# A change to a kernel

A Trainium2 kernel in Tile for eight cores. Each change is traced through the code before it is run; then its result is given, and at the end why.

## The inputs

From the reference program:

~~~python
D_MODEL = 1024
BATCH = 1
SEQ = 256
DEPTH = 2
CHUNK = 64
PLE_DIM = 256
N_MIXERS = 2
N_LAYERS_A = (DEPTH + 1) // 2
N_LAYERS_B = DEPTH // 2
EPS = 1e-6
GMLP_BLOCK = 128
GMLP_DIM = 2 * D_MODEL
GMLP_GROUPS = 8
GMLP_GROUP_DIM = GMLP_DIM // GMLP_GROUPS
MLSTM_INNER = 2 * D_MODEL
MLSTM_HEADS = 8
MLSTM_HEAD_DIM = MLSTM_INNER // MLSTM_HEADS
MLSTM_CONV = 4
QKV_BLOCK = 4
QKV_NBLK = MLSTM_INNER // QKV_BLOCK
D_FF = 2816
N_EXPERTS = 8
TOP_K = 2
kernel_name = 'hybrid_gmlp_mlstm_moe_streaming'
~~~

The reference program's inputs, by name, type and shape, before any split over the cores:

~~~text
x: bfloat16 [1, 256, 1024]
p: bfloat16 [2, 1, 256, 256]
norm_mix: bfloat16 [2, 1024]
norm_ffn: bfloat16 [2, 1024]
norm_ple: bfloat16 [2, 1024]
norm_final: bfloat16 [1024]
ga_w_in: bfloat16 [1, 1024, 4096]
ga_ln_g: bfloat16 [1, 2048]
ga_ln_b: bfloat16 [1, 2048]
ga_w_s: bfloat16 [1, 8, 128, 128]
ga_b_s: bfloat16 [1, 8, 128]
ga_w_out: bfloat16 [1, 2048, 1024]
mb_w_in: bfloat16 [1, 1024, 4096]
mb_conv_w: bfloat16 [1, 4, 2048]
mb_conv_b: bfloat16 [1, 2048]
mb_wq: bfloat16 [1, 512, 4, 4]
mb_wk: bfloat16 [1, 512, 4, 4]
mb_wv: bfloat16 [1, 512, 4, 4]
mb_w_gate: bfloat16 [1, 6144, 16]
mb_b_gate: bfloat16 [1, 16]
mb_norm_g: bfloat16 [1, 2048]
mb_skip: bfloat16 [1, 2048]
mb_w_out: bfloat16 [1, 2048, 1024]
fd_w_gate: bfloat16 [1, 1024, 2816]
fd_w_up: bfloat16 [1, 1024, 2816]
fd_w_down: bfloat16 [1, 2816, 1024]
fe_router: bfloat16 [1, 1024, 8]
fe_w_gate: bfloat16 [1, 8, 1024, 2816]
fe_w_up: bfloat16 [1, 8, 1024, 2816]
fe_w_down: bfloat16 [1, 8, 2816, 1024]
ple_w_proj: bfloat16 [2, 256, 1024]
ple_w_gate: bfloat16 [2, 1024, 1024]
~~~

## The kernel

This version passes the check below. Parts that the changes do not touch are left out, as marked.

~~~python
import concourse.bass as bass
from concourse import mybir
C8 = ("core_a", "core_b", "hbm")
GROUPS = [list(range(8))]
BF = mybir.dt.bfloat16
F32 = mybir.dt.float32
I32 = mybir.dt.int32
ALU = mybir.AluOpType
ACT = mybir.ActivationFunctionType
AX = mybir.AxisListType
EPS = 1e-6
CAP = 128
PBYTES = 46 * 1024
REGIONS = {
    "a": "x_tok h_tok x_oc vg uT ctb vh gT gt1 lbf bsf onf rsw lbr bsr ws wT aT sg0 sg1 vst vsr t1_0 t1_1",
    "b": "zc zt sxT xcT qT kT va xmT gpart grecv fe zer Bc ar Mr mrow W PT hn oT o1 gs sgx",
    "c": "x5g e5 embg x6g th6 s6 hs y esg0 esg1 eat0 eat1 xgf htb hb hrt sel selw swT rtf x5t x6 iota lgr ext osel osw oyb oat osg oswT",
}
def input_shard_spec():
    return {
        "norm_ffn": (None, C8),
        "norm_ple": (None, C8),
# ... lines 23 to 46 left out
def kernel(tc, ins, outs):
    nc = tc.nc
    V, A, P, T, S = nc.vector, nc.scalar, nc.gpsimd, nc.tensor, nc.sync
    out = outs[0]
    from contextlib import ExitStack
    with ExitStack() as st:
# ... lines 53 to 55 left out
        pp = st.enter_context(tc.psum_pool(name="pp", bufs=8))
        def ps(shape, dt=F32):
            return pp.tile(shape, dt, name="ps", tag="ps")
        slots, cursor = {}, {"p": 0, "a": 0, "b": 0, "c": 0}
        region = {n: r for r, names in REGIONS.items() for n in names.split()}
        def sbt(shape, dt, name, tag=None):
            size = 2 if dt == BF else 4
            for d in shape[1:]:
                size *= d
            size = (size + 31) // 32 * 32
            key = tag or name
            if key not in slots:
                r = region.get(key, "p")
                slots[key] = (cursor[r] + (0 if r == "p" else PBYTES), size)
                cursor[r] += size
                assert r != "p" or cursor[r] <= PBYTES, cursor
            off, cap = slots[key]
            assert size <= cap, name
            return sb.tile(shape, dt, name=name, offset=off)
        def wtile(shape, off, name):
            return wp.tile(shape, BF, name=name, offset=off)
        pend = []
        def load(o, i):
            d = S.dma_start(out=o, in_=i)
            for g in pend:
                tc.add_manual_dep(
                    d.ins, g.ins.name,
                    mybir.DependencyInfo(mybir.DependencyClass.Sync, mybir.DependencyReason.DATA), reason="pace")
            return d
        def gate(inst):
            pend.clear()
            pend.append(inst)
# ... lines 88 to 108 left out
        ones = sbt([128, 128], BF, "ones")
# ... lines 110 to 112 left out
        ident = sbt([128, 128], BF, "ident")
        P.memset(ident[:], 0.0)
        P.affine_select(out=ident[:], in_=ident[:], pattern=[[-1, 128]], compare_op=ALU.not_equal,
                        fill=1.0, base=0, channel_multiplier=1)
        warm = sbt([128, 1], F32, "warm")
        def preload(func):
            A.activation(out=warm[:], in_=epst[:], func=func)
        def busy_pe(n):
            wps = ps([128, 512])
            for _ in range(n):
                T.matmul(wps[:], lhsT=ones[:], rhs=wsrc[:], start=True, stop=True)
        preload(ACT.Sqrt)
        busy_pe(5)
        ws = sbt([128, 128], BF, "ws")
        P.dma_start(out=ws[:], in_=ins["ga_w_s"][0, 0])
        bsr = sbt([1, 128], BF, "bsr")
        P.dma_start(out=bsr[:], in_=ins["ga_b_s"][0])
        lbr = sbt([1, 256], BF, "lbr")
        P.dma_start(out=lbr[:], in_=ins["ga_ln_b"][:, :])
        big = sbt([128, 8, 8], BF, "big")
        P.memset(big[:], 0.0)
        P.affine_select(out=big[:], in_=big[:], pattern=[[1, 8], [-1, 8]], compare_op=ALU.not_equal, fill=1.0, base=0,
                        channel_multiplier=0)
        oh = sbt([128, 8], BF, "oh")
        S.dma_start(out=oh[:], in_=big[:].rearrange("p r e -> p (r e)")[:, bass.ds(pid * 8, 8)])
        identf = sbt([128, 128], F32, "identf")
        P.tensor_copy(identf[:], ident[:])
        prB = sbt([21, 128], BF, "prB")
        NF, NP, NM1, CW, CB, NG, SK, LG = 0, 2, 4, 5, 13, 15, 17, 19
# ... lines 142 to 151 left out
        S.dma_start(out=prB[NM1:NM1 + 1], in_=ins["norm_mix"][1:2, bass.ds(pid * 128, 128)])
        def load_fd():
            load(fdg[:], ins["fd_w_gate"][0].rearrange("(c p) f -> p c f", p=128))
            load(fdu[:], ins["fd_w_up"][0].rearrange("(c p) f -> p c f", p=128))
        def load_fdd():
            load(fdd[:, 0:2, :], ins["fd_w_down"][0, 0:256, :].rearrange("(c p) f -> p c f", p=128))
        pw = [wtile([128, 8, 128], 41984 + l * 2560, f"pw{l}") for l in range(2)]
        pj = [wtile([128, 2, 128], 41984 + l * 2560 + 2048, f"pj{l}") for l in range(2)]
        p_tok = sbt([128, 2, 2, 256], BF, "p_tok")
        def load_ple(l):
            if l == 0:
                load(p_tok[:], ins["p"].rearrange("l o (b t) f -> t (l o b) f", b=2).rearrange("t (l b) f -> t l b f", l=2))
            load(pj[l][:], ins["ple_w_proj"][l].rearrange("(c p) f -> p c f", p=128))
            load(pw[l][:], ins["ple_w_gate"][l].rearrange("(c p) f -> p c f", p=128))
        wgt = sbt([128, 3, 2, 16], BF, "wgt")
        min_ = wtile([128, 8, 2, 256], 29696, "min_")
        mout = wtile([128, 2, 1024], 37888, "mout")
        def load_mlstm():
            wgv = ins["mb_w_gate"][0].rearrange("(k r) g -> k r g", k=3)
            for k in range(3):
                load(wgt[:, k], wgv[k, bass.ds(pid * 256, 256), :].rearrange("(c p) g -> p c g", p=128))
            mv = ins["mb_w_in"][0].rearrange("(c p) f -> p c f", p=128)
            for xz in range(2):
                load(min_[:, :, xz, :], mv[:, :, bass.ds(pid * 256 + xz * 2048, 256)])
            load(mout[:], ins["mb_w_out"][0].rearrange("(c p) f -> p c f", p=128))
        NCH, NA = 11, 7
        eg_v = ins["fe_w_gate"][0, 0].rearrange("(c p) f -> p c f", p=128)
        eu_v = ins["fe_w_up"][0, 0].rearrange("(c p) f -> p c f", p=128)
        ed_v = ins["fe_w_down"][0, 0].rearrange("(m p) f -> p m f", p=128)
        chunks = {}
        issued = [0]
        def load_piece(n):
            for _ in range(n):
                k = issued[0]
                if k == 6 * NCH:
                    return
                issued[0] += 1
                j, i = divmod(k, 6)
                off = 47104 + j * 12288 if j < NA else (j - NA) * 12288 if j < NA + 3 else 47104 + (j - NA - 3) * 12288
                c = chunks.setdefault(j, [])
                i, q = divmod(i, 2)
                if q == 0:
                    c.append(wtile([128, 8, 256], off + 4096 * i, f"e{i}_{j}") if i < 2 else wtile([128, 2, 1024], off + 8192, f"ed{j}"))
                if i < 2:
                    load(c[i][:, 4 * q:4 * q + 4, :], (eg_v, eu_v)[i][:, 4 * q:4 * q + 4, j * 256:(j + 1) * 256])
                else:
                    load(c[i][:, q, :], ed_v[:, 2 * j + q, :])
        def rsqrt(o, i, scale=1.0, bias=None):
            A.activation(out=o, in_=i, func=ACT.Sqrt, scale=scale, bias=epst[:] if bias is None else bias)
            V.reciprocal(o, o)
        nt = sbt([128, 4], I32, "nt")
        na = sbt([128, 4], F32, "na")
        nb = sbt([128, 4], F32, "nb")
        def newton_rsqrt(y, v, n):
            t, a, b = nt[:, 0:n], na[:, 0:n], nb[:, 0:n]
            V.tensor_scalar(out=t, in0=v.bitcast(I32), scalar1=1, scalar2=None, op0=ALU.logical_shift_right)
            V.tensor_scalar(out=y.bitcast(I32), in0=t, scalar1=-1.0, scalar2=1597463007.0, op0=ALU.mult, op1=ALU.add)
            for _ in range(2):
                V.tensor_tensor(out=a, in0=y, in1=y, op=ALU.mult)
                V.scalar_tensor_tensor(out=b, in0=a, scalar=-0.5, in1=v, op0=ALU.mult, op1=ALU.mult)
                V.scalar_tensor_tensor(out=y, in0=b, scalar=1.5, in1=y, op0=ALU.add, op1=ALU.mult)
        HB = [slice(0, 128), slice(128, 256)]
        class Norm:
            def __init__(self, gcol, name, smul=1.0, early=None, busy=2):
                self.gcol, self.smul, self.early, self.busy = gcol, smul, early, busy
                self.xg = sbt([128, 256], BF, "xg")
                self.sq = sbt([128, 256], BF, "sq")
                self.sp = sbt([128, 2], F32, "sp")
                self.x = sbt([128, 256], F32, name, tag="x" + str(int(name[1]) % 2))
                self.hr = sbt([128, 8, 256], BF, "hr", tag="hT2" if int(name[1]) % 2 else "hT")
                self.sr = sbt([128, 8, 2], F32, "sr")
                self.outs = [self.hr, self.sr]
                self.nsem = 3
            def half(self, cc, sems, b, xr):
                h = HB[b]
                V.tensor_scalar(out=self.xg[:, h], in0=xr[b][:], scalar1=self.gcol, scalar2=None, op0=ALU.mult)
                A.activation(out=self.sq[:, h], in_=xr[b][:], func=ACT.Square)
                cc.remote_dma_broadcast_einops(self.hr[:, :, h], self.xg[:, h], remote_sem=sems[b], repeat="R p t -> S p R t")
            def finish(self, cc, sems, xr, fill):
                s_ps = ps([128, 2])
                for b in range(2):
# ... lines 233 to 246 left out
                return w
        def extra_part(extra, q, b):
            po = ps([128, 4, 128])
            if extra is not None:
                T.matmul(po[:], lhsT=ident[:], rhs=extra[:, 4 * q:4 * q + 4, HB[b]], start=True, stop=False)
            return po
        def project_pre(x, extra=None):
            pos = {}
            if extra is not None:
                for q in range(2):
                    pos[q, 0] = extra_part(extra, q, 0)
            xr = [ps([128, 128]) for _ in range(2)]
            for b in range(2):
                T.matmul(xr[b][:], lhsT=identf[:], rhs=x[:, HB[b]], start=True, stop=False)
            return xr, pos
        def project(w, a, x, nxt, fill=None, fill2=None, busy=3, after=None, extra=None, pre=None):
            send = sbt([128, 8, 256], BF, "send")
            recv = sbt([128, 8, 256], BF, "recv")
            xr, pos = pre or project_pre(x)
            n = len(w)
            with tc.collective(replica_groups=GROUPS, shared_outs=[recv[:]] + [o[:] for o in nxt.outs], sems=2 + nxt.nsem) as cc:
                for b in range(2):
                    ab = a(b)
                    for q in range(2):
                        po = pos.get((q, b))
                        if po is None:
                            po = extra_part(extra, q, b)
                        for m in range(4):
                            for k in range(n):
                                T.matmul(po[:, m], lhsT=w[k][:, (4 * q + m) * 128:(4 * q + m + 1) * 128], rhs=ab[k],
                                         start=k == 0 and extra is None, stop=k == n - 1 and (extra is None or m == 3))
                        o = send[:, 4 * q:4 * q + 4, HB[b]]
                        if q:
                            sent = A.activation(out=o, in_=po[:], func=ACT.Copy)
                        else:
                            V.tensor_copy(o, po[:])
                    cc.remote_dma_broadcast_einops(recv[:, :, HB[b]], send[:, :, HB[b]], remote_sem=cc.sems[b],
                                                   rearrange="R p S t -> S p R t")
                busy_pe(busy)
                if fill:
                    fill()
                cc.wait_inc(cc.sems[0], 16, acquire=[recv[:, :, HB[0]]])
                cc.wait_inc(cc.sems[1], 16, acquire=[recv[:, :, HB[1]]])
                if after:
                    gate(sent)
                    after()
                for b in range(2):
                    for r in range(8):
                        T.matmul(xr[b][:], lhsT=ident[:], rhs=recv[:, r, HB[b]], start=False, stop=r == 7)
                    nxt.half(cc, cc.sems[2:], b, xr)
                    if b == 0:
                        busy_pe(1)
                return nxt.finish(cc, cc.sems[2:], xr, fill2)
        def rstd_of(sr, act=None):
            v = sbt([128, 2], F32, "rv")
            V.tensor_reduce(out=v[:], in_=sr[:].rearrange("p r b -> p b r"), axis=AX.X, op=ALU.add)
            r = sbt([128, 2], F32, "rstd")
            if act is None:
                newton_rsqrt(r[:], v[:], 2)
            else:
                A.activation(out=r[:], in_=v[:], func=ACT.Sqrt)
                preload(act)
                V.reciprocal(r[:], r[:])
            return r
        def row_of(r, eng=None):
            r_ps = ps([128, 256])
            for b in range(2):
                T.matmul(r_ps[:, b * 128:(b + 1) * 128], lhsT=r[:, b:b + 1].broadcast_to([128, 128]), rhs=identf[:], start=True, stop=True)
            row = sbt([128, 256], F32, "row")
            if eng is None:
                A.activation(out=row[:], in_=r_ps[:], func=ACT.Copy)
            else:
                V.tensor_copy(row[:], r_ps[:])
            return row
# ... lines 321 to 385 left out
        def col(i):
            return pb[:, i:i + 1]
# ... lines 388 to 397 left out
        V.tensor_scalar(out=vrv[:], in0=mv2[:, :, 1], scalar1=EPS, scalar2=None, op0=ALU.add)
        V.tensor_tensor(out=uT[:, 0], in0=u_ps[0][:], in1=row0[:], op=ALU.mult)
# ... lines 400 to 421 left out
        def bdm(i, ct):
            return bd[:, i, ct].rearrange("p n j -> p (n j)")
# ... lines 424 to 428 left out
        def dg_prep():
            for j in range(4):
                for ct in range(2):
                    V.tensor_scalar(out=dg[:, j, ct], in0=ident[:], scalar1=col(CW + 2 * j + ct), scalar2=None, op0=ALU.mult)
        def gate_prep():
            for i in range(3):
                t_ps = ps([128, 2, 128], BF)
                for ct in range(2):
                    T.transpose(t_ps[:, ct], bdm(i, ct), ident[:])
                A.activation(out=bdT[:, 2 * i:2 * i + 2], in_=t_ps[:], func=ACT.Copy)
        def gate_mul():
            G_ps = ps([128, 2, 2, 16])
            for ct in range(2):
                T.matmul(G_ps[:, 0, ct], lhsT=bdT[:, 0 + ct], rhs=wgt[:, 0, ct], start=True, stop=False)
                T.matmul(G_ps[:, 0, ct], lhsT=bdT[:, 2 + ct], rhs=wgt[:, 1, ct], start=False, stop=True)
                T.matmul(G_ps[:, 1, ct], lhsT=bdT[:, 4 + ct], rhs=wgt[:, 2, ct], start=True, stop=True)
            A.activation(out=Gw[:], in_=G_ps[:], func=ACT.Copy)
# ... lines 446 to 449 left out
        FT = [(0, 128), (128, 128), (256, 96)]
        gps = {}
        ple_ps = [[], []]
        def ple_mm(l, hr, b):
            g_ps = ps([128, 128])
            ple_ps[l].append(g_ps)
            for k in range(8):
                T.matmul(g_ps[:], lhsT=hr[:, k, HB[b]], rhs=pw[l][:, k], start=k == 0, stop=k == 7)
        def ffn_early(hr):
            for i in range(2):
                gps[i, 0] = ps([128, 256])
                for k in range(8):
                    T.matmul(gps[i, 0][:, HB[0]], lhsT=(fdg, fdu)[i][:, k, 0:128], rhs=hr[:, k, HB[0]], start=k == 0, stop=k == 7)
# ... lines 463 to 466 left out
        gfr = sbt([1, 128], BF, "gfr")
        P.dma_start(out=gfr[:], in_=ins["norm_final"].rearrange("(o f) -> o f", o=1))
# ... lines 469 to 472 left out
        P.dma_start(out=bgc[:], in_=ins["mb_b_gate"].rearrange("o g -> g o"))
        rtb = sbt([128, 8], BF, "rtb")
        P.dma_start(out=rtb[:], in_=ins["fe_router"][0])
        blk = sbt([128, 32], BF, "blk")
        P.memset(blk[:], 1.0)
        P.affine_select(out=blk[:], in_=blk[:], pattern=[[-4, 32]], compare_op=ALU.is_ge, fill=0.0, base=0,
                        channel_multiplier=1)
        P.affine_select(out=blk[:], in_=blk[:], pattern=[[4, 32]], compare_op=ALU.is_ge, fill=0.0, base=3,
                        channel_multiplier=-1)
        cmask = sbt([128, 256], F32, "cmask")
        P.memset(cmask[:], 0.0)
        P.affine_select(out=cmask[:], in_=cmask[:], pattern=[[1, 256]], compare_op=ALU.is_ge, fill=-1e30, base=0,
                        channel_multiplier=-1)
# ... lines 486 to 490 left out
        P.tensor_scalar(out=bq[:], in0=bd[:, 0].rearrange("p c n j -> p c (n j)"), scalar1=1.0 / 16, scalar2=None, op0=ALU.mult)
        P.tensor_scalar(out=hng[:], in0=pb[:, NG:NG + 2], scalar1=0.5, scalar2=None, op0=ALU.mult)
        P.tensor_scalar(out=hsk[:], in0=pb[:, SK:SK + 2], scalar1=0.5, scalar2=None, op0=ALU.mult)
        P.memset(xmT[:, :, 0:4], 0.0)
        P.memset(va[:, :, 256:257], 1.0)
        P.tensor_scalar(out=b8[:], in0=bgc[:], scalar1=0.125, scalar2=None, op0=ALU.mult)
# ... lines 497 to 500 left out
        FT = [(0, 128), (128, 128), (256, 96)]
        aT = sbt([128, 3, 256], BF, "aT")
        emb = []
        pT = sbt([128, 2, 2, 256], BF, "pT")
        def emb_t(l):
            for c in range(2):
                pt2 = ps([128, 2, 128], BF)
                for b in range(2):
                    T.transpose(pt2[:, b], p_tok[:, l, b, c * 128:(c + 1) * 128], ident[:])
                A.activation(out=pT[:, l, c].rearrange("p (b t) -> p b t", b=2), in_=pt2[:], func=ACT.Copy)
        def emb_e(l):
            e_ps = ps([128, 2, 128])
            for b in range(2):
                for k in range(2):
                    T.matmul(e_ps[:, b], lhsT=pT[:, l, k, b * 128:(b + 1) * 128], rhs=pj[l][:, k], start=k == 0, stop=k == 1)
            e = sbt([128, 2, 128], F32, f"emb{l}")
            A.activation(out=e[:], in_=e_ps[:], func=ACT.Copy, scale=0.5)
            emb.append(e)
        def ffn_mm(i, m, h):
            f0, fn = FT[m]
            if (i, m) not in gps:
                gps[i, m] = ps([128, 256])
            for k in range(8):
                T.matmul(gps[i, m][0:fn, h], lhsT=(fdg, fdu)[i][:, k, f0:f0 + fn], rhs=hr[:, k, h], start=k == 0, stop=k == 7)
        sgs = {}
        def ffn_gate(m):
            fn = FT[m][1]
            t1 = sbt([128, 256], F32, f"t1_{m}", tag=("t1_0", "t1_1", "gt1")[m])
            V.tensor_tensor(out=t1[0:fn], in0=gps[0, m][0:fn], in1=row[0:fn], op=ALU.mult)
            sg = sgs[m] = sbt([128, 256], F32, f"sg{m}", tag=("sg0", "sg1", "vg")[m])
            A.activation(out=sg[0:fn], in_=t1[0:fn], func=ACT.Silu)
        def ffn_rows(m):
            fn = FT[m][1]
            V.tensor_tensor(out=sgs[m][0:fn], in0=sgs[m][0:fn], in1=row[0:fn], op=ALU.mult)
        def ffn_out(m, h=slice(0, 256)):
            fn = FT[m][1]
            V.tensor_tensor(out=aT[0:fn, m, h], in0=sgs[m][0:fn, h], in1=gps[1, m][0:fn, h], op=ALU.mult)
# ... lines 538 to 540 left out
        ALLT = slice(0, 256)
# ... lines 542 to 583 left out
        def lstm_early(hr):
            for ct in range(2):
                m_pss.append(ps([128, 256]))
                m_part(hr, ct, 0)
        def m_part(hr, ct, b):
            for k in range(8):
                T.matmul(m_pss[ct][:, HB[b]], lhsT=min_[:, k, 0, ct * 128:(ct + 1) * 128], rhs=hr[:, k, HB[b]], start=k == 0, stop=k == 7)
# ... lines 591 to 595 left out
            def use3(b, t2):
                T.matmul(x_ps[b][:], lhsT=t2, rhs=ident[:], start=False, stop=True)
                n3.half(cc, cc.sems, b, x_ps)
# ... lines 599 to 609 left out
        def z_proj(ct, ks=range(8)):
            for k in ks:
                T.matmul(z_pss[ct][:], lhsT=min_[:, k, 1, ct * 128:(ct + 1) * 128], rhs=hr[:, k, :], start=k == 0, stop=k == 7)
# ... lines 613 to 625 left out
        for j in range(2):
            v_ps = ps([128, 256])
            vv.append(v_ps)
            for ct in range(2):
                T.matmul(v_ps[:, ct * 128:(ct + 1) * 128], lhsT=xmT[:, ct, 4 + j * 128:4 + (j + 1) * 128], rhs=bdm(2, ct),
                         start=True, stop=True)
        for ct in range(2):
            T.matmul(ga_ps[:], lhsT=Gw[:, 0, ct], rhs=xcT[:, ct], start=False, stop=ct == 1)
        gpart = sbt([16, 256], F32, "gpart")
        w = V.tensor_scalar(out=gpart[:], in0=ga_ps[:], scalar1=b8[:], scalar2=None, op0=ALU.add)
        grecv = sbt([8, 2, 256], F32, "grecv")
        with tc.collective(replica_groups=GROUPS, shared_outs=[grecv[:]], sems=1) as cc:
            inc = cc.remote_dma_broadcast_einops(grecv[:], gpart[:], remote_sem=cc.sems[0], rearrange="R (g S) f -> S R g f")
            cc.wait_inc(cc.sems[0], inc, acquire=[grecv[:]])
        gate(w)
        load_ple(1)
        load_piece(12)
        qT = sbt([128, 2, 256], BF, "qT")
        kT = sbt([128, 2, 256], BF, "kT")
        for ct in range(2):
            q_ps = ps([128, 2, 256])
            T.matmul(q_ps[:, 0], lhsT=bq[:, ct], rhs=xcT[:, ct], start=True, stop=True)
            T.matmul(q_ps[:, 1], lhsT=bdm(1, ct), rhs=xcT[:, ct], start=True, stop=True)
            A.activation(out=qT[:, ct], in_=q_ps[:, 0], func=ACT.Copy)
            V.tensor_copy(kT[:, ct], q_ps[:, 1])
        preload(ACT.Softplus)
        z_proj(0, range(4))
        busy_pe(2)
        for j in range(2):
            V.tensor_copy(va[:, j, 0:256], vv[j][:])
        gg = [ps([128, 256]) for _ in range(2)]
        for g in (1, 0):
            T.matmul(gg[g][:], lhsT=onesf[0:8, :], rhs=grecv[:, g], start=True, stop=True)
        sT = [ps([128, 256]) for _ in range(2)]
        for j in range(2):
# ... lines 661 to 671 left out
        V.tensor_tensor_scan(out=Bc[:], data0=fe[:], data1=zer[:], initial=0.0, op0=ALU.add, op1=ALU.add)
        ar = sbt([128, 256], F32, "ar")
        V.tensor_tensor(out=ar[:], in0=gg[0][:], in1=Bc[:], op=ALU.add)
        Mr = sbt([128, 256], F32, "Mr")
        V.tensor_tensor_scan(out=Mr[:], data0=ar[:], data1=zer[:], initial=0.0, op0=ALU.max, op1=ALU.max)
# ... lines 677 to 685 left out
        P.tensor_tensor(out=mrow[:], in0=Mr[0:1], in1=Bc[0:1], op=ALU.subtract)
        P.tensor_tensor(out=zt[:, 0], in0=zc[:, 0], in1=row[:], op=ALU.mult)
        busy_pe(4)
        PT = sbt([128, 2, 256], BF, "PT")
        W = sbt([128, 2, 256], F32, "W")
# ... lines 691 to 693 left out
        V.tensor_tensor(out=zt[:, 1], in0=z_pss[1][:], in1=row[:], op=ALU.mult)
# ... lines 695 to 707 left out
        def skip_term(ct):
            V.scalar_tensor_tensor(out=sgx[:, ct], in0=zt[:, ct], scalar=1.0, in1=sxT[:, ct], op0=ALU.add, op1=ALU.mult)
# ... lines 710 to 723 left out
        V.scalar_tensor_tensor(out=den[:], in0=qn_ps[:], scalar=-1.0, in1=acol[:, 2:4], op0=ALU.mult, op1=ALU.max)
        V.bn_aggr(out=nmv[:, 0], in_=nst[:, 0])
        V.tensor_tensor(out=den[:], in0=den[:], in1=qn_ps[:], op=ALU.max)
        V.bn_aggr(out=nmv[:, 1], in_=nst[:, 1])
        V.scalar_tensor_tensor(out=den[:], in0=den[:], scalar=EPS, in1=den[:], op0=ALU.mult, op1=ALU.mult)
        V.tensor_tensor(out=den[:], in0=den[:], in1=nmv[:, :, 1], op=ALU.add)
# ... lines 730 to 736 left out
        V.scalar_tensor_tensor(out=nmd[:], in0=nmv[:, 1, 0:1], scalar=-1.0, in1=den[:, 1:2], op0=ALU.mult, op1=ALU.mult)
        V.tensor_scalar(out=hn[:, 0], in0=n_ps[0][:], scalar1=nmv[:, 0, 0:1], scalar2=den[:, 0:1], op0=ALU.subtract, op1=ALU.mult)
        A.activation(out=hn[:, 1], in_=n_ps[1][:], func=ACT.Identity, scale=den[:, 1:2], bias=nmd[:])
        for i in range(2):
            hT_ps = ps([128, 2, 128], BF)
            for ct in range(2):
                T.transpose(hT_ps[:, ct], hn[:, i, ct * 128:(ct + 1) * 128], ident[:])
            V.tensor_tensor(out=o1[:, :, HB[i]], in0=hT_ps[:], in1=gs[:, :, HB[i]], op=ALU.mult)
            V.tensor_tensor(out=oT[:, :, HB[i]], in0=o1[:, :, HB[i]], in1=sgx[:, :, HB[i]], op=ALU.add)
        triu = sbt([128, 128], BF, "triu")
        P.affine_select(out=triu[:], in_=ones[:], pattern=[[1, 128]], compare_op=ALU.is_gt, fill=0.0, base=0,
                        channel_multiplier=-1)
        ext = sbt([128, 8, 256], BF, "ext")
        P.memset(ext[:], 0.0)
        iota = sbt([128, CAP], F32, "iota")
        P.iota(iota[:], pattern=[[1, CAP]], base=0, channel_multiplier=0, allow_small_or_imprecise_dtypes=True)
        rtf = sbt([128, 8], F32, "rtf")
        P.tensor_copy(rtf[:], rtb[:])
        x4 = sbt([128, 256], F32, "x4", tag="x0")
        hrt = sbt([128, 8, 2, 128], BF, "hrt")
        lgr = sbt([128, 8, 18], F32, "lgr")
        class Route:
            outs, nsem = [lgr, hrt], 3
            def __init__(self):
                self.xgf = sbt([128, 256], F32, "xgf")
                self.hb = sbt([128, 256], BF, "hb")
                self.sq = sbt([128, 256], BF, "sq")
                self.htb = sbt([128, 2, 128], BF, "htb")
                self.lgp = sbt([128, 18], F32, "lgp")
            def half(self, cc, sems, b, xr):
                h = HB[b]
                V.tensor_scalar(out=self.xgf[:, h], in0=xr[b][:], scalar1=col(NF + 1), scalar2=None, op0=ALU.mult)
                A.activation(out=self.sq[:, h], in_=xr[b][:], func=ACT.Square)
                A.activation(out=self.hb[:, h], in_=xr[b][:], func=ACT.Copy, scale=col(NF + 1))
            def finish(self, cc, sems, xr, fill):
                ht_ps = [ps([128, 128], BF) for _ in range(2)]
                lg_ps = ps([128, 9, 2])
                for b in range(2):
                    T.matmul(lg_ps[:, 0:8, b], lhsT=self.xgf[:, HB[b]], rhs=rtf[:], start=True, stop=True)
                for b in range(2):
                    T.matmul(lg_ps[:, 8:9, b], lhsT=self.sq[:, HB[b]], rhs=ones[:, 0:1], start=True, stop=True)
                w = V.tensor_copy(self.lgp[:].rearrange("p (e b) -> p e b", b=2), lg_ps[:])
                cc.remote_dma_broadcast_einops(lgr[:], self.lgp[:], remote_sem=sems[0], repeat="R p f -> S p R f")
                for b in range(2):
                    T.transpose(ht_ps[b][:], self.hb[:, HB[b]], ident[:])
                    V.tensor_copy(self.htb[:, b], ht_ps[b][:])
                cc.remote_dma_broadcast_einops(hrt[:], self.htb[:], remote_sem=sems[1], repeat="R p b f -> S p R b f")
                for b in range(2):
                    A.activation(out=x4[:, HB[b]], in_=xr[b][:], func=ACT.Copy)
                busy_pe(6)
                cc.wait_inc(sems[0], 16, acquire=[lgr[:]])
                cc.wait_inc(sems[1], 16, acquire=[hrt[:]])
                return w
        w = project([mout[:, 0], mout[:, 1]], lambda b: [oT[:, ct, HB[b]] for ct in range(2)], x3, Route(),
                    after=lambda: load_piece(2))
        gate(w)
        load_piece(100)
        ls = sbt([128, 9, 2], F32, "ls")
        V.tensor_reduce(out=ls[:].rearrange("p e b -> p (e b)"), in_=lgr[:].rearrange("p r f -> p f r"), axis=AX.X, op=ALU.add)
# ... lines 796 to 799 left out
        lo8 = sbt([128, 8, 2], F32, "lo8")
        V.tensor_tensor(out=lo8[:], in0=ls[:, 0:8, :], in1=oh[:].unsqueeze(2).broadcast_to([128, 8, 2]), op=ALU.mult)
        lo = sbt([128, 2], F32, "lo")
        for b in range(2):
            V.max(out=top[:, b], in_=ls[:, 0:8, b])
        V.tensor_reduce(out=lo[:], in_=lo8[:].rearrange("p e b -> p b e"), axis=AX.X, op=ALU.add)
        mkf = sbt([128, 2], F32, "mkf")
        mk = sbt([128, 2], BF, "mk")
        V.tensor_tensor(out=mk[:], in0=lo[:], in1=top[:, :, 1], op=ALU.is_ge)
        V.tensor_tensor(out=mkf[:], in0=lo[:], in1=top[:, :, 1], op=ALU.is_ge)
        mkr = sbt([128, 2], F32, "mkr")
        V.reciprocal(r4[:], r4[:])
        V.tensor_tensor(out=mkr[:], in0=mkf[:], in1=r4[:], op=ALU.mult)
        rk_ps = ps([128, 2])
        cn_ps = ps([128, 1])
        T.matmul(rk_ps[:, 0:1], lhsT=triu[:], rhs=mk[:, 0:1], start=True, stop=True)
        T.matmul(rk_ps[:, 1:2], lhsT=triu[:], rhs=mk[:, 1:2], start=True, stop=False)
        T.matmul(rk_ps[:, 1:2], lhsT=ones[:], rhs=mk[:, 0:1], start=False, stop=True)
        rk = sbt([128, 2], F32, "rk")
        for b in range(2):
            T.matmul(cn_ps[:], lhsT=ones[:], rhs=mk[:, b:b + 1], start=b == 0, stop=b == 1)
        busy_pe(2)
        V.tensor_copy(rk[:], rk_ps[:])
        cni = sbt([128, 1], I32, "cni")
        V.tensor_copy(cni[:], cn_ps[:])
        selb = sbt([128, 2, CAP], BF, "sel")
        for b in range(2):
            V.tensor_scalar(out=selb[:, b], in0=iota[:], scalar1=rk[:, b:b + 1], scalar2=mkr[:, b:b + 1], op0=ALU.is_equal, op1=ALU.mult)
        count = nc.values_load(cni[0:1, 0:1], min_val=0, max_val=256)
        hs = sbt([128, 8, CAP], BF, "hs")
        for q in range(4):
            hs_ps = ps([128, 2, CAP])
            for c in range(2):
                for b in range(2):
                    T.matmul(hs_ps[:, c], lhsT=hrt[:, q * 2 + c, b], rhs=selb[:, b], start=b == 0, stop=b == 1)
            if q % 2:
                A.activation(out=hs[:, q * 2:q * 2 + 2], in_=hs_ps[:], func=ACT.Copy)
            else:
                V.tensor_copy(hs[:, q * 2:q * 2 + 2], hs_ps[:])
        tt = sbt([128, 2], F32, "tt")
        def combine():
            V.tensor_tensor(out=tt[:], in0=top[:, :, 0], in1=top[:, :, 1], op=ALU.add)
            V.scalar_tensor_tensor(out=tt[:], in0=lo[:], scalar=2.0, in1=tt[:], op0=ALU.mult, op1=ALU.subtract)
            V.tensor_tensor(out=tt[:], in0=tt[:], in1=r4[:], op=ALU.mult)
            A.activation(out=tt[:], in_=tt[:], func=ACT.Tanh, scale=0.5)
            V.tensor_scalar(out=tt[:], in0=tt[:], scalar1=0.5, scalar2=0.5, op0=ALU.mult, op1=ALU.add)
            V.tensor_tensor(out=tt[:], in0=tt[:], in1=mkf[:], op=ALU.mult)
        with tc.If(count > CAP):
            combine()
            ork = sbt([128, 2], F32, "ork")
            osel = sbt([128, 2, CAP], BF, "osel")
            osw = sbt([128, 2, CAP], BF, "osw")
            oswT = sbt([CAP, 2, 128], BF, "oswT")
            ohs = sbt([128, 8, CAP], BF, "ohs", tag="send")
            V.tensor_scalar(out=ork[:], in0=rk[:], scalar1=-float(CAP), scalar2=None, op0=ALU.add)
            o_ps = ps([CAP, 2, 128], BF)
            for b in range(2):
                V.tensor_scalar(out=osel[:, b], in0=iota[:], scalar1=ork[:, b:b + 1], scalar2=mkr[:, b:b + 1], op0=ALU.is_equal, op1=ALU.mult)
                V.tensor_scalar(out=osw[:, b], in0=iota[:], scalar1=ork[:, b:b + 1], scalar2=tt[:, b:b + 1], op0=ALU.is_equal, op1=ALU.mult)
                T.transpose(o_ps[:, b], osw[:, b], ident[:])
            V.tensor_copy(oswT[:], o_ps[:])
            for q in range(2):
                g_ps = ps([128, 4, CAP])
                for c in range(4):
                    for b in range(2):
                        T.matmul(g_ps[:, c], lhsT=hrt[:, q * 4 + c, b], rhs=osel[:, b], start=b == 0, stop=b == 1)
                V.tensor_copy(ohs[:, q * 4:q * 4 + 4], g_ps[:])
            oy = sbt([CAP, 1024], F32, "oy", tag="hT")
            V.memset(oy[:], 0.0)
            ow = sbt([128, 2, 8, 128], BF, "ow", tag="recv")
            od = sbt([128, 1024], BF, "od", tag="xd")
            with tc.For_i(0, 22) as i:
                S.dma_start(out=ow[:, 0], in_=eg_v[:, :, bass.ds(i * 128, 128)])
                S.dma_start(out=ow[:, 1], in_=eu_v[:, :, bass.ds(i * 128, 128)])
                S.dma_start(out=od[:], in_=ins["fe_w_down"][0, 0][bass.ds(i * 128, 128), :])
                o2 = ps([128, 2, CAP])
                for u in range(2):
                    for k in range(8):
                        T.matmul(o2[:, u], lhsT=ow[:, u, k], rhs=ohs[:, k], start=k == 0, stop=k == 7)
                osg = sbt([128, CAP], F32, "osg")
                A.activation(out=osg[:], in_=o2[:, 0], func=ACT.Silu)
                oat = sbt([128, CAP], BF, "oat")
                V.tensor_tensor(out=oat[:], in0=osg[:], in1=o2[:, 1], op=ALU.mult)
                for q in range(2):
                    o_y = ps([CAP, 512])
                    T.matmul(o_y[:], lhsT=oat[:], rhs=od[:, q * 512:(q + 1) * 512], start=True, stop=True)
                    V.tensor_tensor(out=oy[:, q * 512:(q + 1) * 512], in0=oy[:, q * 512:(q + 1) * 512], in1=o_y[:], op=ALU.add)
            oyb = sbt([CAP, 1024], BF, "oyb")
            V.tensor_copy(oyb[:], oy[:])
            for m in range(8):
                e_ps = ps([128, 2, 128])
                T.matmul(e_ps[:], lhsT=oyb[:, m * 128:(m + 1) * 128], rhs=oswT[:], start=True, stop=True)
                V.tensor_copy(ext[:, m].rearrange("p (b t) -> p b t", b=2), e_ps[:])
        YC = [(c * 256, 256) for c in range(4)]
        y_ps = [ps([CAP, n]) for _, n in YC]
        ats = []
        def down(j):
            for hh, (c0, cn) in enumerate(YC):
                for m in range(2):
                    T.matmul(y_ps[hh][:], lhsT=ats[j][:, m], rhs=chunks[j][2][:, m, c0:c0 + cn],
                             start=j == 0 and m == 0, stop=j == NCH - 1 and m == 1)
        for j in range(NCH):
            g, u, d = chunks[j]
            gu = ps([128, 4, CAP])
            for i, wt in enumerate((g, u)):
                for m in range(2):
                    for k in range(8):
                        T.matmul(gu[:, i * 2 + m], lhsT=wt[:, k, m * 128:(m + 1) * 128], rhs=hs[:, k], start=k == 0, stop=k == 7)
            if j > 0:
                down(j - 1)
            if j == 1:
                combine()
                selw = sbt([128, 2, CAP], BF, "selw")
                swT = sbt([CAP, 256], BF, "swT")
                sw_ps = ps([CAP, 2, 128], BF)
                for b in range(2):
                    V.tensor_scalar(out=selw[:, b], in0=iota[:], scalar1=rk[:, b:b + 1], scalar2=tt[:, b:b + 1], op0=ALU.is_equal, op1=ALU.mult)
                    T.transpose(sw_ps[:, b], selw[:, b], ident[:])
                V.tensor_copy(swT[:].rearrange("p (b t) -> p b t", b=2), sw_ps[:])
                emb_t(1)
            if j == 2:
                emb_e(1)
                gf_ps = ps([128, 128])
                T.matmul(gf_ps[:], lhsT=ones[0:1, :], rhs=gfr[:], start=True, stop=True)
                gfb = sbt([128, 128], F32, "gfb")
                V.tensor_copy(gfb[:], gf_ps[:])
                embg = sbt([128, 2, 128], F32, "embg")
                P.tensor_tensor(out=embg[:], in0=emb[1][:], in1=gfb[:].unsqueeze(1).broadcast_to([128, 2, 128]), op=ALU.mult)
            sg = sbt([128, 2, CAP], F32, f"esg{j % 2}")
            A.activation(out=sg[:], in_=gu[:, 0:2], func=ACT.Silu)
            at = sbt([128, 2, CAP], BF, f"eat{j % 2}")
            V.tensor_tensor(out=at[:], in0=sg[:], in1=gu[:, 2:4], op=ALU.mult)
            ats.append(at)
        pre = project_pre(x4, ext)
        down(NCH - 1)
        y = sbt([CAP, 1024], BF, "y")
        V.tensor_copy(y[:, 0:256], y_ps[0][:])
        A.activation(out=y[:, 256:512], in_=y_ps[1][:], func=ACT.Copy)
        V.tensor_copy(y[:, 512:768], y_ps[2][:])
        A.activation(out=y[:, 768:], in_=y_ps[3][:], func=ACT.Copy)
        n5 = Norm(col(NP + 1), "x5", 4.0, early=lambda hr: ple_mm(1, hr, 0))
        x5t = sbt([128, 2, 128], F32, "x5t")
        x5g = sbt([128, 2, 128], F32, "x5g")
        def turn5():
            x5_ps = ps([128, 2, 128])
            for b in range(2):
                T.matmul(x5_ps[:, b], lhsT=n5.x[:, HB[b]], rhs=identf[:], start=True, stop=True)
            A.activation(out=x5t[:], in_=x5_ps[:], func=ACT.Copy)
            P.tensor_tensor(out=x5g[:], in0=x5t[:], in1=gfb[:].unsqueeze(1).broadcast_to([128, 2, 128]), op=ALU.mult)
        project([y[:]], lambda b: [swT[:, HB[b]]], x4, n5, extra=ext, pre=pre, fill2=turn5)
        hr, sr, x5 = n5.hr, n5.sr, n5.x
        x6 = sbt([128, 2, 128], F32, "x6")
        x6g = sbt([128, 2, 128], BF, "x6g")
        s6 = sbt([128, 2], F32, "s6")
        th6 = sbt([128, 2, 128], F32, "th6")
        yr = sbt([128, 8, 2, 128], BF, "hrt")
        s6r = sbt([128, 8, 2], F32, "s6r")
        with tc.collective(replica_groups=GROUPS, shared_outs=[yr[:], s6r[:]], sems=3) as cc:
            def use6(b, t2):
                V.tensor_tensor(out=x6g[:, b], in0=x5g[:, b], in1=t2, op=ALU.add)
                cc.remote_dma_broadcast_einops(yr[:, :, b], x6g[:, b], remote_sem=cc.sems[b], repeat="R p f -> S p R f")
            th = ple(1, hr, sr, F32, use6, embg)
            preload(ACT.Sqrt)
            for b in range(2):
                V.scalar_tensor_tensor(out=x6[:, b], in0=th[:, b], scalar=1.0, in1=emb[1][:, b], op0=ALU.add, op1=ALU.mult)
            for b in range(2):
                V.tensor_tensor(out=x6[:, b], in0=x5t[:, b], in1=x6[:, b], op=ALU.add)
# ... lines 967 to 972 left out
        V.tensor_reduce(out=v6[:], in_=s6r[:].rearrange("p r b -> p b r"), axis=AX.X, op=ALU.add)
# ... lines 974 to 981 left out
~~~

## The check

Each version is built for the chip and then run in the instruction-level simulator with its race detector on. The run must end, and the outputs must be finite and agree with the reference within bounds. A version can fail by a data race, a semaphore race, a deadlock, NaN or inf, wrong values, a read of memory that it has not written, or a refusal by the build. The simulator fills memory that was never written with NaN and refuses most reads of bytes that still belong to an earlier tile. Tile gives a tile its slot at its first write; tiles of one tag take their slots in the order in which the code first writes them, while other ready work may be reordered; a deadlock over slots is found when the kernel is built. The race detector takes semaphore waits and drains, with what follows from them, as order. Queue order serves between TensorE's matmuls and transposes, except in the row-tile case below; on another engine it does not order a compute instruction's write after an earlier compute instruction's read, whatever the distance. It also counts as data races, when nothing orders them, two engines on one PSUM bank and 32-partition quadrant, reads included; two matmuls from different row tiles of one tiling mode into one bank and quadrant; and two Pool instructions in which different Q7 cores both read or both write the same 16 partitions, the cores being counted from each operand's start partition. A wait on an engine's compute instruction covers its earlier compute instructions. Most reads of SBUF or PSUM bytes last written under another tensor's name are refused, padding included.

## Change 1, to the kernel above

~~~diff
--- before.py
+++ after.py
@@ -10,6 +10,7 @@
 AX = mybir.AxisListType
 EPS = 1e-6
 CAP = 128
+CAP1 = 104
 PBYTES = 46 * 1024
 REGIONS = {
     "a": "x_tok h_tok x_oc vg uT ctb vh gT gt1 lbf bsf onf rsw lbr bsr ws wT aT sg0 sg1 vst vsr t1_0 t1_1",
@@ -155,10 +156,12 @@
             load(fdu[:], ins["fd_w_up"][0].rearrange("(c p) f -> p c f", p=128))
         def load_fdd():
             load(fdd[:, 0:2, :], ins["fd_w_down"][0, 0:256, :].rearrange("(c p) f -> p c f", p=128))
-        pw = [wtile([128, 8, 128], 41984 + l * 2560, f"pw{l}") for l in range(2)]
-        pj = [wtile([128, 2, 128], 41984 + l * 2560 + 2048, f"pj{l}") for l in range(2)]
+        pw, pj = [], []
         p_tok = sbt([128, 2, 2, 256], BF, "p_tok")
         def load_ple(l):
+            off = (41984, 47104)[l]
+            pw.append(wtile([128, 8, 128], off, f"pw{l}"))
+            pj.append(wtile([128, 2, 128], off + 2048, f"pj{l}"))
             if l == 0:
                 load(p_tok[:], ins["p"].rearrange("l o (b t) f -> t (l o b) f", b=2).rearrange("t (l b) f -> t l b f", l=2))
             load(pj[l][:], ins["ple_w_proj"][l].rearrange("(c p) f -> p c f", p=128))
@@ -175,6 +178,7 @@
                 load(min_[:, :, xz, :], mv[:, :, bass.ds(pid * 256 + xz * 2048, 256)])
             load(mout[:], ins["mb_w_out"][0].rearrange("(c p) f -> p c f", p=128))
         NCH, NA = 11, 7
+        edx = sbt([128, 1024], BF, "edx")
         eg_v = ins["fe_w_gate"][0, 0].rearrange("(c p) f -> p c f", p=128)
         eu_v = ins["fe_w_up"][0, 0].rearrange("(c p) f -> p c f", p=128)
         ed_v = ins["fe_w_down"][0, 0].rearrange("(m p) f -> p m f", p=128)
@@ -187,15 +191,16 @@
                     return
                 issued[0] += 1
                 j, i = divmod(k, 6)
-                off = 47104 + j * 12288 if j < NA else (j - NA) * 12288 if j < NA + 3 else 47104 + (j - NA - 3) * 12288
-                c = chunks.setdefault(j, [])
+                off = 47104 + j * 12288 if j < NA else (j - NA) * 12288
+                c = chunks.setdefault(j, [None, None, {}])
                 i, q = divmod(i, 2)
-                if q == 0:
-                    c.append(wtile([128, 8, 256], off + 4096 * i, f"e{i}_{j}") if i < 2 else wtile([128, 2, 1024], off + 8192, f"ed{j}"))
                 if i < 2:
+                    if q == 0:
+                        c[i] = wtile([128, 8, 256], off + 4096 * i, f"e{i}_{j}")
                     load(c[i][:, 4 * q:4 * q + 4, :], (eg_v, eu_v)[i][:, 4 * q:4 * q + 4, j * 256:(j + 1) * 256])
                 else:
-                    load(c[i][:, q, :], ed_v[:, 2 * j + q, :])
+                    c[2][q] = edx if k == 6 * NCH - 1 else wtile([128, 1024], off + 8192 + 2048 * q, f"ed{j}_{q}")
+                    load(c[2][q][:], ed_v[:, 2 * j + q, :])
         def rsqrt(o, i, scale=1.0, bias=None):
             A.activation(out=o, in_=i, func=ACT.Sqrt, scale=scale, bias=epst[:] if bias is None else bias)
             V.reciprocal(o, o)
@@ -638,8 +643,7 @@
             inc = cc.remote_dma_broadcast_einops(grecv[:], gpart[:], remote_sem=cc.sems[0], rearrange="R (g S) f -> S R g f")
             cc.wait_inc(cc.sems[0], inc, acquire=[grecv[:]])
         gate(w)
-        load_ple(1)
-        load_piece(12)
+        load_piece(14)
         qT = sbt([128, 2, 256], BF, "qT")
         kT = sbt([128, 2, 256], BF, "kT")
         for ct in range(2):
@@ -755,6 +759,7 @@
         x4 = sbt([128, 256], F32, "x4", tag="x0")
         hrt = sbt([128, 8, 2, 128], BF, "hrt")
         lgr = sbt([128, 8, 18], F32, "lgr")
+        gfb = sbt([128, 128], F32, "gfb")
         class Route:
             outs, nsem = [lgr, hrt], 3
             def __init__(self):
@@ -783,7 +788,11 @@
                 cc.remote_dma_broadcast_einops(hrt[:], self.htb[:], remote_sem=sems[1], repeat="R p b f -> S p R b f")
                 for b in range(2):
                     A.activation(out=x4[:, HB[b]], in_=xr[b][:], func=ACT.Copy)
-                busy_pe(6)
+                emb_t(1)
+                gf_ps = ps([128, 128])
+                T.matmul(gf_ps[:], lhsT=ones[0:1, :], rhs=gfr[:], start=True, stop=True)
+                V.tensor_copy(gfb[:], gf_ps[:])
+                busy_pe(4)
                 cc.wait_inc(sems[0], 16, acquire=[lgr[:]])
                 cc.wait_inc(sems[1], 16, acquire=[hrt[:]])
                 return w
@@ -825,7 +834,6 @@
         selb = sbt([128, 2, CAP], BF, "sel")
         for b in range(2):
             V.tensor_scalar(out=selb[:, b], in0=iota[:], scalar1=rk[:, b:b + 1], scalar2=mkr[:, b:b + 1], op0=ALU.is_equal, op1=ALU.mult)
-        count = nc.values_load(cni[0:1, 0:1], min_val=0, max_val=256)
         hs = sbt([128, 8, CAP], BF, "hs")
         for q in range(4):
             hs_ps = ps([128, 2, CAP])
@@ -844,7 +852,7 @@
             A.activation(out=tt[:], in_=tt[:], func=ACT.Tanh, scale=0.5)
             V.tensor_scalar(out=tt[:], in0=tt[:], scalar1=0.5, scalar2=0.5, op0=ALU.mult, op1=ALU.add)
             V.tensor_tensor(out=tt[:], in0=tt[:], in1=mkf[:], op=ALU.mult)
-        with tc.If(count > CAP):
+        def overflow():
             combine()
             ork = sbt([128, 2], F32, "ork")
             osel = sbt([128, 2, CAP], BF, "osel")
@@ -852,18 +860,19 @@
             oswT = sbt([CAP, 2, 128], BF, "oswT")
             ohs = sbt([128, 8, CAP], BF, "ohs", tag="send")
             V.tensor_scalar(out=ork[:], in0=rk[:], scalar1=-float(CAP), scalar2=None, op0=ALU.add)
-            o_ps = ps([CAP, 2, 128], BF)
+            oa, ob = ps([128, 512]), ps([128, 512])
+            o_ps = oa[:, 0:256].rearrange("p (b t) -> p b t", b=2)
             for b in range(2):
                 V.tensor_scalar(out=osel[:, b], in0=iota[:], scalar1=ork[:, b:b + 1], scalar2=mkr[:, b:b + 1], op0=ALU.is_equal, op1=ALU.mult)
                 V.tensor_scalar(out=osw[:, b], in0=iota[:], scalar1=ork[:, b:b + 1], scalar2=tt[:, b:b + 1], op0=ALU.is_equal, op1=ALU.mult)
-                T.transpose(o_ps[:, b], osw[:, b], ident[:])
-            V.tensor_copy(oswT[:], o_ps[:])
+                T.matmul(o_ps[:, b], lhsT=osw[:, b], rhs=ident[:], start=True, stop=True)
+            V.tensor_copy(oswT[:], o_ps)
             for q in range(2):
-                g_ps = ps([128, 4, CAP])
+                g_ps = ob[:].rearrange("p (c n) -> p c n", c=4)
                 for c in range(4):
                     for b in range(2):
                         T.matmul(g_ps[:, c], lhsT=hrt[:, q * 4 + c, b], rhs=osel[:, b], start=b == 0, stop=b == 1)
-                V.tensor_copy(ohs[:, q * 4:q * 4 + 4], g_ps[:])
+                V.tensor_copy(ohs[:, q * 4:q * 4 + 4], g_ps)
             oy = sbt([CAP, 1024], F32, "oy", tag="hT")
             V.memset(oy[:], 0.0)
             ow = sbt([128, 2, 8, 128], BF, "ow", tag="recv")
@@ -872,7 +881,7 @@
                 S.dma_start(out=ow[:, 0], in_=eg_v[:, :, bass.ds(i * 128, 128)])
                 S.dma_start(out=ow[:, 1], in_=eu_v[:, :, bass.ds(i * 128, 128)])
                 S.dma_start(out=od[:], in_=ins["fe_w_down"][0, 0][bass.ds(i * 128, 128), :])
-                o2 = ps([128, 2, CAP])
+                o2 = oa[:, 0:256].rearrange("p (u n) -> p u n", u=2)
                 for u in range(2):
                     for k in range(8):
                         T.matmul(o2[:, u], lhsT=ow[:, u, k], rhs=ohs[:, k], start=k == 0, stop=k == 7)
@@ -881,62 +890,75 @@
                 oat = sbt([128, CAP], BF, "oat")
                 V.tensor_tensor(out=oat[:], in0=osg[:], in1=o2[:, 1], op=ALU.mult)
                 for q in range(2):
-                    o_y = ps([CAP, 512])
+                    o_y = ob
                     T.matmul(o_y[:], lhsT=oat[:], rhs=od[:, q * 512:(q + 1) * 512], start=True, stop=True)
                     V.tensor_tensor(out=oy[:, q * 512:(q + 1) * 512], in0=oy[:, q * 512:(q + 1) * 512], in1=o_y[:], op=ALU.add)
             oyb = sbt([CAP, 1024], BF, "oyb")
             V.tensor_copy(oyb[:], oy[:])
             for m in range(8):
-                e_ps = ps([128, 2, 128])
-                T.matmul(e_ps[:], lhsT=oyb[:, m * 128:(m + 1) * 128], rhs=oswT[:], start=True, stop=True)
-                V.tensor_copy(ext[:, m].rearrange("p (b t) -> p b t", b=2), e_ps[:])
-        YC = [(c * 256, 256) for c in range(4)]
-        y_ps = [ps([CAP, n]) for _, n in YC]
+                e_ps = (oa, ob)[m % 2][:, 0:256].rearrange("p (b t) -> p b t", b=2)
+                T.matmul(e_ps, lhsT=oyb[:, m * 128:(m + 1) * 128], rhs=oswT[:], start=True, stop=True)
+                V.tensor_copy(ext[:, m].rearrange("p (b t) -> p b t", b=2), e_ps)
+        y_ps = [ps([CAP, 256]) for _ in range(4)]
+        gus = [ps([128, 4, CAP]) for _ in range(2)]
+        for gu in gus:
+            V.memset(gu[:, :, CAP1:CAP], 0.0)
         ats = []
-        def down(j):
-            for hh, (c0, cn) in enumerate(YC):
-                for m in range(2):
-                    T.matmul(y_ps[hh][:], lhsT=ats[j][:, m], rhs=chunks[j][2][:, m, c0:c0 + cn],
-                             start=j == 0 and m == 0, stop=j == NCH - 1 and m == 1)
-        for j in range(NCH):
-            g, u, d = chunks[j]
-            gu = ps([128, 4, CAP])
-            for i, wt in enumerate((g, u)):
+        def up(j, n):
+            for i in range(2):
                 for m in range(2):
                     for k in range(8):
-                        T.matmul(gu[:, i * 2 + m], lhsT=wt[:, k, m * 128:(m + 1) * 128], rhs=hs[:, k], start=k == 0, stop=k == 7)
-            if j > 0:
-                down(j - 1)
-            if j == 1:
-                combine()
-                selw = sbt([128, 2, CAP], BF, "selw")
-                swT = sbt([CAP, 256], BF, "swT")
-                sw_ps = ps([CAP, 2, 128], BF)
-                for b in range(2):
-                    V.tensor_scalar(out=selw[:, b], in0=iota[:], scalar1=rk[:, b:b + 1], scalar2=tt[:, b:b + 1], op0=ALU.is_equal, op1=ALU.mult)
-                    T.transpose(sw_ps[:, b], selw[:, b], ident[:])
-                V.tensor_copy(swT[:].rearrange("p (b t) -> p b t", b=2), sw_ps[:])
-                emb_t(1)
-            if j == 2:
-                emb_e(1)
-                gf_ps = ps([128, 128])
-                T.matmul(gf_ps[:], lhsT=ones[0:1, :], rhs=gfr[:], start=True, stop=True)
-                gfb = sbt([128, 128], F32, "gfb")
-                V.tensor_copy(gfb[:], gf_ps[:])
-                embg = sbt([128, 2, 128], F32, "embg")
-                P.tensor_tensor(out=embg[:], in0=emb[1][:], in1=gfb[:].unsqueeze(1).broadcast_to([128, 2, 128]), op=ALU.mult)
+                        T.matmul(gus[j % 2][:, i * 2 + m, 0:n], lhsT=chunks[j][i][:, k, m * 128:(m + 1) * 128], rhs=hs[:, k, 0:n],
+                                 start=k == 0, stop=k == 7)
+        def act(j):
+            gu = gus[j % 2]
             sg = sbt([128, 2, CAP], F32, f"esg{j % 2}")
             A.activation(out=sg[:], in_=gu[:, 0:2], func=ACT.Silu)
             at = sbt([128, 2, CAP], BF, f"eat{j % 2}")
             V.tensor_tensor(out=at[:], in0=sg[:], in1=gu[:, 2:4], op=ALU.mult)
             ats.append(at)
-        pre = project_pre(x4, ext)
+        def down(j):
+            for hh in range(4):
+                for m in range(2):
+                    T.matmul(y_ps[hh][:], lhsT=ats[j][:, m], rhs=chunks[j][2][m][:, hh * 256:(hh + 1) * 256],
+                             start=j == 0 and m == 0, stop=j == NCH - 1 and m == 1)
+        up(0, CAP)
+        act(0)
+        combine()
+        selw = sbt([128, 2, CAP], BF, "selw")
+        swT = sbt([CAP, 256], BF, "swT")
+        sw_ps = ps([CAP, 2, 128], BF)
+        for b in range(2):
+            V.tensor_scalar(out=selw[:, b], in0=iota[:], scalar1=rk[:, b:b + 1], scalar2=tt[:, b:b + 1], op0=ALU.is_equal, op1=ALU.mult)
+        up(1, CAP)
+        for b in range(2):
+            T.transpose(sw_ps[:, b], selw[:, b], ident[:])
+        V.tensor_copy(swT[:].rearrange("p (b t) -> p b t", b=2), sw_ps[:])
+        count = nc.values_load(cni[0:1, 0:1], min_val=0, max_val=256)
+        with tc.If(count > CAP):
+            overflow()
+        down(0)
+        act(1)
+        for j in range(2, NCH):
+            with tc.If(count > CAP1) as many:
+                up(j, CAP)
+            with many.Else():
+                up(j, CAP1)
+            down(j - 1)
+            act(j)
+        pend.clear()
+        load_ple(1)
         down(NCH - 1)
         y = sbt([CAP, 1024], BF, "y")
         V.tensor_copy(y[:, 0:256], y_ps[0][:])
         A.activation(out=y[:, 256:512], in_=y_ps[1][:], func=ACT.Copy)
         V.tensor_copy(y[:, 512:768], y_ps[2][:])
         A.activation(out=y[:, 768:], in_=y_ps[3][:], func=ACT.Copy)
+        pre = project_pre(x4, ext)
+        embg = sbt([128, 2, 128], F32, "embg")
+        def emb_last():
+            emb_e(1)
+            P.tensor_tensor(out=embg[:], in0=emb[1][:], in1=gfb[:].unsqueeze(1).broadcast_to([128, 2, 128]), op=ALU.mult)
         n5 = Norm(col(NP + 1), "x5", 4.0, early=lambda hr: ple_mm(1, hr, 0))
         x5t = sbt([128, 2, 128], F32, "x5t")
         x5g = sbt([128, 2, 128], F32, "x5g")
@@ -946,7 +968,7 @@
                 T.matmul(x5_ps[:, b], lhsT=n5.x[:, HB[b]], rhs=identf[:], start=True, stop=True)
             A.activation(out=x5t[:], in_=x5_ps[:], func=ACT.Copy)
             P.tensor_tensor(out=x5g[:], in0=x5t[:], in1=gfb[:].unsqueeze(1).broadcast_to([128, 2, 128]), op=ALU.mult)
-        project([y[:]], lambda b: [swT[:, HB[b]]], x4, n5, extra=ext, pre=pre, fill2=turn5)
+        project([y[:]], lambda b: [swT[:, HB[b]]], x4, n5, fill=emb_last, extra=ext, pre=pre, fill2=turn5)
         hr, sr, x5 = n5.hr, n5.sr, n5.x
         x6 = sbt([128, 2, 128], F32, "x6")
         x6g = sbt([128, 2, 128], BF, "x6g")
~~~

### Trace

1. The hunks, in order.
 - `CAP1 = 104` is added.
 - `pw`/`pj` become lists filled in `load_ple`, with layer 1 at byte 47104.
 - `edx`, a [128, 1024] bf16 tile, is added.
 - `load_piece` puts chunk j≥7 at (j-7)*12288 and splits `ed` into two tiles.
 - `load_ple(1)` moves to the end, and `load_piece(12)` becomes 14.
 - `gfb`, `emb_t(1)` and the `gf_ps` matmul move into `Route.finish`.
 - The overflow block becomes a function on two PSUM tiles, `oa` and `ob`.
 - The expert loop uses two fixed `gus` tiles, a memset, and If/Else per chunk.
 - `project_pre` moves after the `y` copies, and `emb_e(1)`/`embg` move into `fill`.

2. Weight bytes. Chunks 0..6 lie at 47104 + j*12288, ending at 133120 as before. Chunks 7, 8 and 9 are at 0, 12288 and 24576. Chunk 10 starts at 36864: gate to 40960, up to 45056, `ed10_0` to 47104. Its last half would start at 47104, inside chunk 0. For k = 65, `edx if k == 6 * NCH - 1` diverts it, since divmod(65, 6) = (10, 5) gives i=2, q=1. Chunk 10 therefore stops exactly where chunk 0 begins.

3. Who held chunk 10's bytes? `min_` occupies 29696..37888, `mout` 37888..41984, and `pw[0]`/`pj[0]` end at 44544. The old `pw[1]` at 44544..47104 would have collided with it, but has moved. `mout` is last read by the Route `project`; `load_piece(100)` follows that call in the code. `min_` is last read by `z_proj`, after `load_piece(14)`. Reaching chunk 9 there would need 54 pieces issued. Earlier `load_piece` calls are not printed; this change adds only two pieces to the printed count, and the first seven chunks hold 42.

4. Layer-1 weights at 47104: `pw1` takes 2048 bytes and `pj1` 512, all inside `e0_0` (47104..51200). The last reader of `e0_0` is `up(0, CAP)`, well before `load_ple(1)` in code order and outside any If. The new tile waits for its release. `pend.clear()` drops only the pacing edges, while the release dependency remains. Readers `emb_e(1)` and `ple_mm(1, ...)` come later. List indices hold if `load_ple(0)` ran first; that call is not printed, but layer 0 is consumed earlier.

5. Is `down` indexed properly? `chunks.setdefault(j, [None, None, {}])` gives a dict at index 2. Trip j=0 reads `chunks[0][2][0]` and `[1]`, each [128, 1024], sliced 0:256 up to 768:1024. Trip j=10 reads `ed10_0` and `edx`. Both were loaded, under those names.

6. Space of region "p": `edx` adds 2048 bytes against the assertion at 47104. `gfb` was already in "p". The printed tiles of "p" come to roughly 44 KB, but many allocations are left out, so the sum cannot be formed. This remains a residual risk for the build. Region "c" keeps the same names; only their order changes, so its total is unchanged.

7. PSUM slots, eight of tag "ps". First writes after the `hs` stage: gus[0], gus[1] by memset, `sw_ps`, `oa`, `ob`, then four `y_ps` at `down(0)`. `sw_ps` is freed by the `swT` copy, and `oa`/`ob` after the overflow block. The peak before `down(0)` is 4, then 2+4 = 6 through the loop. At the end `project_pre` writes pos 0 and 1 beside the four `y_ps` (6 in total, since both `gus` are free once `act(10)` has read them), then `xr` (at most 8). No cycle forms.

8. In `Route.finish`, are `pt2` twice and `gf_ps` too many beside `xr` (2)? `lg_ps` and `ht_ps` are released by their copies, and `pt2` by ScalarE copies. None waits on the remote semaphores. `gfr` is [1, 128] and `ones[0:1, :]` gives K=1. `gfb` is written there before `embg` and `turn5` read it.

9. Columns 104..127 of `gus`. `up(j, CAP1)` writes 0:104, while `act` reads `gu[:, 0:2]` at full width. `up(0, CAP)` and `up(1, CAP)` write both tiles at full width, so no unwritten byte is read. Values: with count ≤ 104, `selb` has no rank equal to 104..127, so those `hs` columns are zero and the two full passes leave zeros. Silu(0)*0 = 0. With count > 104 the If branch writes all 128. j=2 reuses gus[0], j=10 reuses gus[0] again; the zeros persist. Start flags clear written-bits over the bank, not data, as the Trainium skill says of PSUM. The four groups in a bank run one after another to completion, so clearing bits harms none.

10. Does `up(j)` overwrite before `act(j-2)` read? The dependence is on the same tile, and every branch writes that tile. `at` for j=2 overwrites eat0, last read by `down(0)`, traced earlier. `down` accumulates across the Ifs in four banks that nothing else writes.

11. Overflow. `o_ps[:, b]` now receives `osw[:, b]` transposed via a matmul with `ident`, [CAP, 128] fp32, copied to bf16. `ob` as [128, 4, 128] is one 2 KiB bank. In the For_i, `o2` and `o_y` use `oa` and `ob` with full writes before reads. `combine()` runs twice, but it rebuilds `tt` from `top`, `lo`, `r4` and `mkf`, all unchanged, so the value is the same.

12. Could SyncE hang on an If? All chunk loads precede the branches on its queue. Chunk 10 formerly needed chunk 0's bytes, released only inside the loop; now no load before the first If depends on work after it. `load_ple(1)` follows the last If. `count` comes from `cni`, computed earlier, and each Else directly follows its If.

13. `emb_last` runs as `fill`, after the sends: `e_ps` needs one slot, pT layer 1 exists, and `embg` is an SBUF-only GpSimd multiply. `embg` is first used in `ple(1, ...)` later. `project_pre(x4, ext)` runs after the overflow has filled `ext`.

14. Weighing. The riskiest new read is `gu[:, 0:2]` over columns that the short branch skips; `up(0, CAP)` and `up(1, CAP)` with the zero `hs` columns close it. Chunk 10's end is closed by the `edx` line. What remains is the unseen "p" total and unprinted load counts. The forecast is a pass.

Verdict before the run: it passes the check (chance of passing: 77 in 100).

### Result

The version passed the check.

## Why change 1 passed

A near version deadlocked:

~~~text
concourse.bass_interp.DeadlockException: Deadlock detected!
Tile ps_1478 (needed by I-1465, BassTileConditionalBlock from kernel.py::937) is waiting for a slot of tag 'ps' (without tag= or offset=, a tile's tag is its name) of pool 'pp' (bufs=8); only 2 of that tag's slots are held (by ps_1365, ps_1366), but this control-flow block can't start until as many are free as its body uses.
If the tiles on a line above must be live at the same time, raise bufs= for their tag or give some of them another tag.
Core 0, ins I-1578, InstMatmult from kernel.py::922 deadlocked waiting for instruction I-1576, InstMatmult from kernel.py::899 to start in instruction I-1578
[cut]
~~~

From that version to this one:

~~~diff
--- before.py
+++ after.py
@@ -861,16 +861,17 @@
             ohs = sbt([128, 8, CAP], BF, "ohs", tag="send")
             V.tensor_scalar(out=ork[:], in0=rk[:], scalar1=-float(CAP), scalar2=None, op0=ALU.add)
-            o_ps = ps([CAP, 2, 128], BF)
+            oa, ob = ps([128, 512]), ps([128, 512])
+            o_ps = oa[:, 0:256].rearrange("p (b t) -> p b t", b=2)
             for b in range(2):
                 V.tensor_scalar(out=osel[:, b], in0=iota[:], scalar1=ork[:, b:b + 1], scalar2=mkr[:, b:b + 1], op0=ALU.is_equal, op1=ALU.mult)
                 V.tensor_scalar(out=osw[:, b], in0=iota[:], scalar1=ork[:, b:b + 1], scalar2=tt[:, b:b + 1], op0=ALU.is_equal, op1=ALU.mult)
-                T.transpose(o_ps[:, b], osw[:, b], ident[:])
-            V.tensor_copy(oswT[:], o_ps[:])
+                T.matmul(o_ps[:, b], lhsT=osw[:, b], rhs=ident[:], start=True, stop=True)
+            V.tensor_copy(oswT[:], o_ps)
             for q in range(2):
-                g_ps = ps([128, 4, CAP])
+                g_ps = ob[:].rearrange("p (c n) -> p c n", c=4)
                 for c in range(4):
                     for b in range(2):
                         T.matmul(g_ps[:, c], lhsT=hrt[:, q * 4 + c, b], rhs=osel[:, b], start=b == 0, stop=b == 1)
-                V.tensor_copy(ohs[:, q * 4:q * 4 + 4], g_ps[:])
+                V.tensor_copy(ohs[:, q * 4:q * 4 + 4], g_ps)
             oy = sbt([CAP, 1024], F32, "oy", tag="hT")
             V.memset(oy[:], 0.0)
@@ -881,5 +882,5 @@
                 S.dma_start(out=ow[:, 1], in_=eu_v[:, :, bass.ds(i * 128, 128)])
                 S.dma_start(out=od[:], in_=ins["fe_w_down"][0, 0][bass.ds(i * 128, 128), :])
-                o2 = ps([128, 2, CAP])
+                o2 = oa[:, 0:256].rearrange("p (u n) -> p u n", u=2)
                 for u in range(2):
                     for k in range(8):
@@ -890,5 +891,5 @@
                 V.tensor_tensor(out=oat[:], in0=osg[:], in1=o2[:, 1], op=ALU.mult)
                 for q in range(2):
-                    o_y = ps([CAP, 512])
+                    o_y = ob
                     T.matmul(o_y[:], lhsT=oat[:], rhs=od[:, q * 512:(q + 1) * 512], start=True, stop=True)
                     V.tensor_tensor(out=oy[:, q * 512:(q + 1) * 512], in0=oy[:, q * 512:(q + 1) * 512], in1=o_y[:], op=ALU.add)
@@ -896,7 +897,7 @@
             V.tensor_copy(oyb[:], oy[:])
             for m in range(8):
-                e_ps = ps([128, 2, 128])
-                T.matmul(e_ps[:], lhsT=oyb[:, m * 128:(m + 1) * 128], rhs=oswT[:], start=True, stop=True)
-                V.tensor_copy(ext[:, m].rearrange("p (b t) -> p b t", b=2), e_ps[:])
+                e_ps = (oa, ob)[m % 2][:, 0:256].rearrange("p (b t) -> p b t", b=2)
+                T.matmul(e_ps, lhsT=oyb[:, m * 128:(m + 1) * 128], rhs=oswT[:], start=True, stop=True)
+                V.tensor_copy(ext[:, m].rearrange("p (b t) -> p b t", b=2), e_ps)
         y_ps = [ps([CAP, 256]) for _ in range(4)]
         gus = [ps([128, 4, CAP]) for _ in range(2)]
~~~

The place most likely to break is the start of `with tc.If(count > CAP):`, now after `up(1, CAP)`. Both `gus` tiles are live there: `act(1)` reads gus[1] after the block, and `up(2, …)` rewrites gus[0]. `sw_ps` is released by the `swT` copy, and the four `y_ps` are first written later, in `down(0)`. So six of the eight "ps" slots can come free.

The deciding rule comes from the message: a control-flow block "can't start until as many are free as its body uses". Here the body takes two tiles, `oa, ob = ps([128, 512]), ps([128, 512])`, and every later `o_ps`, `g_ps`, `o2`, `o_y` and `e_ps` is a view of them.

In the near version the body called `ps` for `o_ps` (1), `g_ps` (2), `o2` (1), `o_y` (2) and `e_ps` (8), 14 calls in the unrolled Python. The message says only 2 slots were held, by ps_1365 and ps_1366, likely the two `gus`; the six left were not enough, and the held two could not be freed before the block. How the builder counts or caps the need is not shown; the kernel before change 1 passed with the same 14 calls in a pool of eight slots, so the need is not the bare number of calls.

Before change 1 the same allocations were safe because the If stood after the `hs` copies and before the first `gu` and `y_ps` writes.

On a chip. No chip run of this version is shown, and a pass in the simulator leaves that open.

The trace in hindsight. The forecast was right. Step 7 came nearest: its live set, two `gus` plus `oa` and `ob`, is correct, but it never asked whether a block must reserve its body's slots before starting, the rule the near version met. Step 12 asked about a hang at the If, only for the loads.

Step 6 is false: "come to roughly 44 KB". The printed tiles of "p", with `edx` 2048 and `gfb` 512, add up to about 35 KB. The pass settles that the full total fits.

Step 3 misstates one extent: the old `pw[1]` ended at 46592, and the bytes from there to 47104 were `pj[1]`; the collision it names stands.

Steps 3 and 4 rested on unprinted `load_piece` and `load_ple(0)` calls; the pass settles both in the simulator. Step 9's zero columns are sound from the code, though at a count of 104 an unselected token can have rank 104; `mkr` is zero there and clears it.

To carry over. When a conditional block moves to a place where pool tiles are live across it, count the slots its whole body takes against those free at its start, rather than counting only the tiles live at once inside it.
